# A change to a kernel

A Trainium2 kernel in raw Bass. Each change is traced through the code before it is run; then its result is given, and at the end why.

## The inputs

From the reference program:

~~~python
D_MODEL = 1024
BATCH = 1
SEQ = 1024
DEPTH = 1
HEAD_DIM = 64
Q_BLOCK = 128
NSA_HEADS = 8
NSA_KV = 1
NSA_GROUP = NSA_HEADS // NSA_KV
CMP_STRIDE = 16
CMP_LEN = 2 * CMP_STRIDE
CMP_HID = 256
SEL_BLOCK = 64
SEL_TOPK = 8
NSA_WINDOW = 512
SB_HEADS = 4
SWA_HEADS = 4
SWA_KV = 2
SWA_GROUP = SWA_HEADS // SWA_KV
SWA_WINDOW = 128
N_EXPERTS = 16
N_GROUPS = 4
EXPERTS_PER_GROUP = N_EXPERTS // N_GROUPS
TOP_K = 2
D_EXPERT = D_MODEL // 2
MOE_BLOCK = 512
N_BRANCH = 3
EPS = 1e-6
NEG = -1e30
BIG = 1e30
A_WIDTH = NSA_HEADS * HEAD_DIM
B_WIDTH = SB_HEADS * HEAD_DIM
C_WIDTH = SWA_HEADS * HEAD_DIM
IN_WIDTHS = (A_WIDTH, 6 * NSA_KV * HEAD_DIM, 3 * NSA_HEADS, 3 * B_WIDTH, C_WIDTH, 2 * SWA_KV * HEAD_DIM, N_BRANCH * D_MODEL)
N_IN = sum(IN_WIDTHS)
kernel_name = "hybrid_nsa_stickbreak_swa_moe"
f32 = jnp.float32
_drawn_inputs = setup_inputs
def setup_inputs(seed: int = 0) -> dict:
    key = jax.random.key(seed)
    ks = jax.random.split(key, 27)
    nrm = lambda k, shape, s: jax.random.normal(k, shape, f32) * s
    L, D, HD = DEPTH, D_MODEL, HEAD_DIM
    return {
        "x": nrm(ks[0], (BATCH, SEQ, D), 1.0),
        "c": nrm(ks[1], (BATCH, D), 1.0),
        "w_ada": nrm(ks[2], (L, D, 6 * D), 0.5 * D ** -0.5),
        "b_ada": nrm(ks[3], (L, 6 * D), 0.02),
        "g_norm_mix": 1.0 + nrm(ks[4], (L, D), 0.02),
        "g_norm_moe": 1.0 + nrm(ks[5], (L, D), 0.02),
        "w_in": nrm(ks[6], (L, D, N_IN), D ** -0.5),
        "cmp_pe_k": nrm(ks[7], (L, CMP_LEN, HD), 0.02),
        "cmp_w1_k": nrm(ks[8], (L, CMP_LEN * HD, CMP_HID), (CMP_LEN * HD) ** -0.5),
        "cmp_w2_k": nrm(ks[9], (L, CMP_HID, HD), CMP_HID ** -0.5),
        "cmp_pe_v": nrm(ks[10], (L, CMP_LEN, HD), 0.02),
        "cmp_w1_v": nrm(ks[11], (L, CMP_LEN * HD, CMP_HID), (CMP_LEN * HD) ** -0.5),
        "cmp_w2_v": nrm(ks[12], (L, CMP_HID, HD), CMP_HID ** -0.5),
        "nsa_q_gain": 1.0 + nrm(ks[13], (L, HD), 0.02),
        "nsa_k_gain": 1.0 + nrm(ks[14], (L, 3, HD), 0.02),
        "swa_q_gain": 1.0 + nrm(ks[15], (L, HD), 0.02),
        "swa_k_gain": 1.0 + nrm(ks[16], (L, HD), 0.02),
        "swa_sinks": nrm(ks[17], (L, SWA_HEADS), 1.0),
        "w_branch_a": nrm(ks[18], (L, A_WIDTH, D), A_WIDTH ** -0.5),
        "w_branch_b": nrm(ks[19], (L, B_WIDTH, D), B_WIDTH ** -0.5),
        "w_branch_c": nrm(ks[20], (L, C_WIDTH, D), C_WIDTH ** -0.5),
        "w_out": nrm(ks[21], (L, D, D), D ** -0.5),
        "w_router": nrm(ks[22], (D, N_EXPERTS), D ** -0.5),
        "router_bias": nrm(ks[23], (N_EXPERTS,), 0.01),
        "w_exp_gate": nrm(ks[24], (L, N_EXPERTS, D, D_EXPERT), D ** -0.5),
        "w_exp_up": nrm(ks[25], (L, N_EXPERTS, D, D_EXPERT), D ** -0.5),
        "w_exp_down": nrm(ks[26], (L, N_EXPERTS, D_EXPERT, D), D_EXPERT ** -0.5),
    }
def setup_inputs(seed=0):
    import zlib
    import numpy as np
    out = dict(_drawn_inputs(seed))
    spreads = {}
    factors = {'g_norm_mix': 6.001,
     'g_norm_moe': 2.734,
     'cmp_pe_k': 8.0,
     'cmp_w2_k': 2.855,
     'cmp_pe_v': 8.0,
     'nsa_q_gain': 8.0,
     'nsa_k_gain': 8.0,
     'swa_q_gain': 6.429,
     'swa_k_gain': 6.577,
     'swa_sinks': 187.451}
    for name, (base, spread) in spreads.items():
        noise = np.random.default_rng([zlib.crc32(name.encode()), seed]).standard_normal(out[name].shape)
        drawn = base * np.exp(spread * noise) if base else spread * noise
        out[name] = __import__('jax').numpy.asarray(drawn.astype(out[name].dtype))
    for name, factor in factors.items():
        out[name] = (out[name] * factor).astype(out[name].dtype)
    return out
~~~

## The kernel

This version passes the check below. Parts that the changes do not touch are left out, as marked.

~~~python
from contextlib import ExitStack
import numpy as np
import concourse.bass as bass
from concourse import mybir
ALU = mybir.AluOpType
ACT = mybir.ActivationFunctionType
AX = mybir.AxisListType
F32 = mybir.dt.float32
F32R = mybir.dt.float32r
BF16 = mybir.dt.bfloat16
I32 = mybir.dt.int32
U32 = mybir.dt.uint32
P = 128
BANK = 512
HD = 64
EPS = 1e-6
MASKED = -1e30
NSA_H, SB_H, SWA_H = 8, 4, 4
CMP_STRIDE, CMP_LEN, CMP_HID = 16, 32, 256
SEL_BLOCK, SEL_TOPK, NSA_WINDOW = 64, 8, 512
N_GROUPS = 4
ROW_POS, ROW_SEL, AUG = 64, 96, 112
GELU_C = 1.5957691216057308
FORCE, TAKEN, TAKEN_MIN = 1e30, 3e30, 2.5e30
SLOT = 4096
# ... lines 26 to 32 left out
        self.eng, self.sem, self.n = eng, sem, 0
# ... lines 34 to 38 left out
def hybrid_trunk(nc, x, c, w_ada, b_ada, g_norm_mix, g_norm_moe, w_in, cmp_pe_k, cmp_w1_k, cmp_w2_k, cmp_pe_v,
                 cmp_w1_v, cmp_w2_v, nsa_q_gain, nsa_k_gain, swa_q_gain, swa_k_gain, swa_sinks, w_branch_a,
                 w_branch_b, w_branch_c, w_out, w_router, router_bias, w_exp_gate, w_exp_up, w_exp_down, out):
    _, T, D = x.shape
    NT, NK = T // P, D // P
    NE, DE = w_exp_gate.shape[1], w_exp_gate.shape[3]
    A_W, B_W, C_W = NSA_H * HD, SB_H * HD, SWA_H * HD
    NC = T // CMP_STRIDE - 1
# ... lines 47 to 54 left out
    x2d = x.rearrange("b t d -> (b t) d")
    out2d = out.rearrange("b t d -> (b t) d")
# ... lines 57 to 59 left out
    with ctx:
        def sb(name, shape, dt=F32):
            return ctx.enter_context(nc.sbuf_tensor(name, shape, dt))
# ... lines 63 to 66 left out
        def sem(name):
            return ctx.enter_context(nc.semaphore(name))
        arena = [twice(f"arena{i}", [P, 2 * SLOT]) for i in range(3)]
        def part_of(i, a=0, b=SLOT, r=0):
            return arena[i // 2][r][:, i % 2 * SLOT + a:i % 2 * SLOT + b]
# ... lines 72 to 84 left out
        bc, bc_r = twice("bc", [P, 8 * T])
        qbT, kbT, qcT, kcT = (bc[:, 2 * T * i:2 * T * (i + 1)].rearrange("p (g t) -> p g t", g=2) for i in range(4))
        ga_bc, gm_bc = sb("ga_bc", [P, D]), sb("gm_bc", [P, D])
# ... lines 88 to 90 left out
        swa_bias = sb("swa_bias", [P, SWA_H, 2 * P])
# ... lines 92 to 104 left out
        psum = ctx.enter_context(nc.psum_tensor("psum", [P, 8, BANK], F32))
# ... lines 106 to 224 left out
        before = None
# ... lines 226 to 251 left out
                s["T"].append(slots[tile0]["cmp"])
# ... lines 253 to 331 left out
        GATE_BANK = psum[:, 3, :]
        gate_w = [part_of(0, i * NK * P, (i + 1) * NK * P).rearrange("p (k n) -> p k n", k=NK) for i in range(3)]
        z_stage = [part_of(0, 3 * NK * P + i * BANK, 3 * NK * P + (i + 1) * BANK) for i in range(2)]
        gate_in, branch_in = [sem(f"gate_in{i}") for i in range(3)], [sem(f"branch_in{i}") for i in range(2)]
        g_full, z_ok = sem("g_full"), sem("z_ok")
        z_out, z_in = [sem("z_out0"), sem("z_out1")], [sem("z_in0"), sem("z_in1")]
# ... lines 338 to 340 left out
        def branch_w(m):
            a = m % 4 * NK * P
            return part_of(4 + m // 4, a, a + NK * P).rearrange("p (k n) -> p k n", k=NK)
        def z_group(m):
            return part_of(2 + m % 2, 0, 6 * BANK)
        oT = heads[:, :].rearrange("p (n k t) -> p n k t", n=NT, k=NK)
        yT = bc[:, :].rearrange("p (k t) -> p k t", k=NK)
        x1 = heads[:, :].rearrange("p (n d) -> p n d", n=NT)
        gated = kv[:, 2 * BANK:3 * BANK]
        xr = [kv[:, (2 + i) * D:(3 + i) * D] for i in range(2)]
# ... lines 351 to 361 stand in the diff
            "out_full", "x1_ok", "x1_sq", "x1_rstd", "xn2_ok", "xn2_out", "xn2T_full", "h2T_act", "h2T_dve", "rt_full"))
        wr_in = sem("wr_in")
        mod_rows, mod_rows_act, x1_out = sem("mod_rows"), sem("mod_rows_act"), sem("x1_out")
        a2_bc, b2_bc = kv[:, 0:D], kv[:, D:2 * D]
        route = [kv[:, i * P:(i + 1) * P] for i in range(12)]
        r3 = [r.rearrange("p (n e) -> p n e", n=NT) for r in route]
        iota_e, iota_m = sb("iota_e", [P, NE]), sb("iota_m", [P, NT])
        chosen = sb("chosen", [P, P], BF16)
        ones_b, before_b = sb("ones_b", [P, P], BF16), sb("before_b", [P, P], BF16)
# ... lines 371 to 385 stand in the diff
        def w_raw(e, i):
            return part_of(3 * (e % 2) + i)
# ... lines 388 to 404 stand in the diff
        @block.sync
        def _(sp):
            def load(i):
# ... lines 408 to 417 left out
            for n in range(2):
                sp.dma_start(xt[n], x2d[n * P:(n + 1) * P, :]).then_inc(x_in[n], 16)
            for i in ORDER[0:5]:
                load(i)
            for n in range(2, NT):
                sp.dma_start(xt[n], x2d[n * P:(n + 1) * P, :]).then_inc(x_in[n], 16)
# ... lines 424 to 435 left out
            sp.dma_start(rbias[:, :], router_bias.partition_broadcast(P)).then_inc(wr_in, 16)
            for g in range(N_GATE):
                sp.wait_ge(z_ok, g + 1)
# ... lines 439 to 446 stand in the diff
                                 ).then_inc(branch_in[m // 4], 16)
            for i in range(2):
# ... lines 449 to 452 left out
            sp.wait_ge(t_full, n_g)
            sp.wait_ge(pv_done, n_v)
# ... lines 455 to 460 stand in the diff
            def load_expert(e, i):
                w = (wge, wue, wde)[i]
                sp.dma_start(as_k(w_raw(e, i), i), w[e]).then_inc(expert_w[3 * (e % 2) + i], 16)
            sp.wait_ge(mix_done, 3 * 2 * NK)
            for i in range(3):
                load_expert(1, i)
            load_expert(0, 2)
# ... lines 468 to 481 stand in the diff
            sp.wait_ge(dest_ok, 1)
            for e in range(2, NE):
                b_next = sp.value_load(plan_i[0:1, NE + e - 1:NE + e], min_val=1, max_val=N_BLK - 1)
                for i, read in enumerate((gate_full, up_full, y_full)):
# ... lines 486 to 500 stand in the diff
            one(pool.memset(ident[:, :], 0.0))
            one(pool.affine_select(out=ident[:, :], in_=ident[:, :], compare_op=ALU.not_equal, fill=1.0, base=0,
                                   pattern=[[-1, P]], channel_multiplier=1))
            one(pool.tensor_copy(identb[:, :], ident[:, :]))
            one(pool.memset(gain[ROW_POS:ROW_SEL, 0:1], 8.0))
            one(pool.memset(ones_f[:, :], 1.0))
# ... lines 507 to 513 left out
            pool.dma_start(ga_bc[:, :], b_ada[0, 2 * D:3 * D].partition_broadcast(P)).then_inc(gain_in, 16)
            pool.dma_start(gm_bias, b_ada[0, 5 * D:6 * D].partition_broadcast(P)).then_inc(gain_in, 16)
# ... lines 516 to 539 left out
            for t, base, step, mult in ((tri_causal, 0, -1, 1), (tri_low, -1, 1, -1), (tri_strict, -1, -1, 1)):
                one(pool.memset(t[:, :], 0.0))
                one(pool.affine_select(out=t[:, :], in_=t[:, :], compare_op=ALU.is_ge, fill=MASKED, base=base,
                                       pattern=[[step, P]], channel_multiplier=mult))
            one(pool.memset(stair[:, :], 0.0))
            one(pool.affine_select(out=stair[:, :], in_=stair[:, :], compare_op=ALU.is_ge, fill=MASKED,
                                   base=16 * 56 - (CMP_LEN - 1), pattern=[[-CMP_STRIDE, 120]], channel_multiplier=1))
            one(pool.iota(swa_bias[:, 0, :], pattern=[[-1, 2 * P]], base=P, channel_multiplier=1,
                          allow_small_or_imprecise_dtypes=True))
# ... lines 549 to 555 left out
            for k in (kwinT, kslcT):
                pos = k[ROW_POS:ROW_SEL, :]
                one(pool.iota(pos, pattern=[[1, T]], base=0, channel_multiplier=0, allow_small_or_imprecise_dtypes=True))
                one(pool.affine_select(out=pos, in_=pos, compare_op=ALU.is_equal, fill=0.0, base=0,
                                       pattern=[[0, T]], channel_multiplier=1))
            blocks = kslcT[ROW_SEL:AUG, :]
            one(pool.memset(blocks, 1.0))
            one(pool.affine_select(out=blocks, in_=blocks, compare_op=ALU.is_ge, fill=0.0, base=0,
                                   pattern=[[1, T]], channel_multiplier=-SEL_BLOCK))
            one(pool.affine_select(out=blocks, in_=blocks, compare_op=ALU.is_ge, fill=0.0, base=SEL_BLOCK - 1,
                                   pattern=[[-1, T]], channel_multiplier=SEL_BLOCK))
            cend = kcmpT[ROW_POS:ROW_SEL, :]
            one(pool.iota(cend, pattern=[[CMP_STRIDE, NC + 1]], base=CMP_LEN - 1, channel_multiplier=0,
                          allow_small_or_imprecise_dtypes=True))
            one(pool.affine_select(out=cend, in_=cend, compare_op=ALU.is_equal, fill=0.0, base=0,
                                   pattern=[[0, NC + 1]], channel_multiplier=1))
            one(pool.iota(force[:, :, :], pattern=[[-2, NT], [1, NSEL]], base=0, channel_multiplier=0,
                          allow_small_or_imprecise_dtypes=True))
            pool.iota(stp[:, 30:31], pattern=[[0, 1]], base=0, channel_multiplier=1,
                      allow_small_or_imprecise_dtypes=True).then_inc(tables, 1)
# ... lines 576 to 581 left out
            for m, r in enumerate(rides):
# ... lines 583 to 585 left out
                    pool.wait_ge(sb_arg, m)
                pool.tensor_scalar(zl[:, 0:w], zs[:, 0:w], 40.0, 0.0, ALU.subtract, ALU.max).then_inc(sb_sp, 1)
            one(pool.iota(iota_e[:, :], pattern=[[1, NE]], base=0, channel_multiplier=0,
# ... lines 589 to 632 stand in the diff
            act.wait_ge(rowsT, 1)
            act.wait_ge(cond_ok, 1)
            act.activation(cond[:, :], cols[:, 0:NK], ACT.Exp, scale=-1.0).then_inc(cond_e, 1)
# ... lines 636 to 709 left out
            for q, s in enumerate(slots):
                u = s["unit"]
                if u:
# ... lines 713 to 717 left out
                    col = {"win": 0, "slc": NSA_H, "swa": 2 * NSA_H}[k] + u["h"]
# ... lines 719 to 722 left out
                    act.activation(prob[q % 2][:, 0:w], src, ACT.Exp, bias=negm[:, q % 4:q % 4 + 1],
                                   accum_out=den[:, u["n"] % 2, col:col + 1]).then_inc(p_ok, 1)
# ... lines 725 to 741 left out
                if r:
# ... lines 743 to 745 left out
                    act.activation(zs[:, 0:w], score_buf(r)[:, 0:w], ACT.Copy).then_inc(sb_z, 1)
                g, ks = gate_steps(q)
                if NK - 1 in ks:
# ... lines 749 to 751 left out
                    act.activation(z_stage[g % 2], GATE_BANK, ACT.Copy).then_inc(z_ok, 1)
# ... lines 753 to 755 left out
            act.wait_ge(mix_done, 3 * 2 * NK)
            act.wait_ge(y_ok, 4 * NK)
            act.wait_ge(mod_rows, 1)
            act.activation(a2_bc.rearrange("p (a d) -> p a d", a=2), psum[:, 4:6, :], ACT.Copy).then_inc(mod_rows_act, 1)
            for n in range(NT + 1):
                if n < NT:
# ... lines 762 to 764 left out
                    act.activation(xr[n % 2], x1[:, n, :], ACT.Square, accum_out=st[:, SSX:SSX + 1]).then_inc(x1_sq, 1)
                if n:
                    act.wait_ge(xn2T_full, n)
                    act.activation(h2T[:, 4:8, :], psum[:, 5, :].rearrange("p (k t) -> p k t", k=4),
                                   ACT.Copy).then_inc(h2T_act, 1)
            act.wait_ge(rt_full, NT)
            act.activation(route[0], psum[:, 6, 0:P], ACT.Sigmoid).then_inc(score_ok, 1)
            def expert_weights_hi(e, b_e):
                for i, read in enumerate((gate_full, up_full, y_full)):
# ... lines 774 to 776 left out
                    for c in range(2):
                        cs = slice(c * SLOT // 2, (c + 1) * SLOT // 2)
                        act.activation(ew_hi[i][:, cs], w_raw(e, i)[:, cs], ACT.Copy).then_inc(w_hi_ok, 1)
            def expert_tokens_hi():
                for h in range(2):
# ... lines 782 to 801 stand in the diff
                if e:
                    expert_weights_hi(e, b_e)
                with act.Fori(b_e, b_next) as j:
                    expert_out_act(j)
                    act.wait_ge(gate_full, j + 2)
                    act.activation(silu_g, psum[:, 0, :], ACT.Silu).then_inc(silu_ok, 1)
                    act.wait_ge(aT_full, j * 2 + 1)
                    act.activation(aT_hi[:, 0:2, :], psum[:, 4, 0:2 * P].rearrange("p (k t) -> p k t", k=2),
                                   ACT.Copy).then_inc(aT_hi_ok, 1)
                    act.wait_ge(aT_full, j * 2 + 2)
                    act.activation(aT_hi[:, 2:4, :], psum[:, 7, 0:2 * P].rearrange("p (k t) -> p k t", k=2),
                                   ACT.Copy).then_inc(aT_hi_ok, 1)
# ... lines 814 to 822 stand in the diff
            dve.wait_ge(rowsT, 1)
            own(dve.tensor_copy(peT[:, :], psum[:, 7, P:P + CMP_LEN]))
            dve.tensor_copy(cols[:, :], psum[:, 7, 0:9 * NK]).then_inc(cond_ok, 1)
# ... lines 826 to 1115 left out
            for n in range(NT + 1):
                if n < NT:
                    dve.wait_ge(out_full, n + 1)
                    dve.wait_ge(xr_in[n % 2], 16 * (n // 2 + 1))
                    if n:
                        dve.wait_ge(xn2_ok, n)
# ... lines 1122 to 1124 left out
                    dve.tensor_tensor(x1[:, n, :], x1[:, n, :], xr[n % 2], ALU.add).then_inc(x1_ok, 1)
# ... lines 1126 to 1128 left out
                if n < NT:
# ... lines 1130 to 1135 left out
                    dve.tensor_tensor(xn2, xn2, b2_bc, ALU.add).then_inc(xn2_ok, 1)
            score, val, t_a, oh1, oh2, t_b = r3[0], r3[1], r3[2], r3[3], r3[4], r3[5]
            dve.wait_ge(routing_tables, 1)
            dve.wait_ge(wr_in, 32)
            dve.wait_ge(score_ok, 1)
# ... lines 1141 to 1155 left out
            def first_best(dst, src, tmp_, mx, w):
# ... lines 1157 to 1161 left out
                own(dve.tensor_tensor(dst, tmp_, b3(mx, w), ALU.is_equal))
            first_best(g3[4], g3[0], g3[1], red[0], N_GROUPS)
            own(dve.tensor_scalar(g_[4], g_[4], -MASKED, MASKED, ALU.mult, ALU.add))
            own(dve.tensor_tensor(v4, v4, g_[4].unsqueeze(2).to_broadcast([P, NG8, NE // N_GROUPS]), ALU.add))
            first_best(oh1, val, t_a, red[0], NE)
            own(dve.scalar_tensor_tensor(val, oh1, 2 * MASKED, val, ALU.mult, ALU.add))
            first_best(oh2, val, t_a, red[0], NE)
# ... lines 1169 to 1175 stand in the diff
            for n in range(1, NT):
                own(dve.tensor_tensor(run[:, n, :], run[:, n - 1, :], tot[:, n - 1, :], ALU.add))
            cnt = route[8][:, 64:64 + NE]
            own(dve.tensor_tensor(cnt, run[:, NT - 1, :], tot[:, NT - 1, :], ALU.add))
            t8 = route[2].rearrange("p (e m) -> p e m", e=NE)
            own(dve.tensor_tensor(t8, cnt.unsqueeze(2).to_broadcast([P, NE, NT]),
                                  iota_m[:, :].unsqueeze(1).to_broadcast([P, NE, NT]), ALU.is_gt))
            nb, base, last = plan_f[:, 0:NE], plan_f[:, NE:2 * NE], plan_f[:, 2 * NE:2 * NE + 1]
# ... lines 1184 to 1189 left out
            own(dve.tensor_copy(last, ends[:, NE - 1:NE]))
            own(dve.tensor_scalar(plan_f[:, 2 * NE + 1:2 * NE + 2], last, -1.0, float(N_BLK), ALU.mult, ALU.add))
            own(dve.tensor_copy(plan_i[:, :], plan_f[:, :]))
            own(dve.tensor_tensor(pos, pos, run, ALU.add))
            own(dve.scalar_tensor_tensor(pos, base.unsqueeze(1).to_broadcast([P, NT, NE]), float(P), pos,
                                         ALU.mult, ALU.add))
            for j, oh in enumerate((oh1, oh2)):
# ... lines 1197 to 1202 stand in the diff
            own(dve.tensor_tensor(red[1], w12[:, 0, :], w12[:, 1, :], ALU.add))
# ... lines 1204 to 1209 stand in the diff
                    dve.wait_ge(w_hi_ok, 6 * e + c + 1)
                    dve.tensor_tensor(ew_lo(e, i)[:, cs], w_raw(e, i)[:, cs], ew_hi[i][:, cs].bitcast(F32),
                                      ALU.subtract).then_inc(w_lo_ok, 1)
            def expert_tokens_lo(j):
                for h in range(2):
                    dve.wait_ge(xs_hi_ok, j * 2 + h + 1)
# ... lines 1216 to 1229 stand in the diff
                b_e, b_next = b_next, dve.value_load(plan_i[0:1, NE + e + 1:NE + e + 2], min_val=1, max_val=N_BLK - 1)
# ... lines 1231 to 1237 stand in the diff
                        cs = slice(c * 2 * P, (c + 1) * 2 * P)
                        dve.tensor_tensor(act_a[:, cs], silu_g[:, cs], psum[:, 1, cs], ALU.mult).then_inc(a_ok, 1)
                    for c in range(2):
                        dve.wait_ge(aT_hi_ok, j * 2 + c + 1)
                        ins = dve.tensor_tensor(aT_lo[:, 2 * c:2 * c + 2, :],
                                                psum[:, (4, 7)[c], 0:2 * P].rearrange("p (k t) -> p k t", k=2),
# ... lines 1244 to 1258 stand in the diff
                c = r % 4 * 4
                pe.wait_ge(ada_ok, r + 1)
                for j in range(4):
# ... lines 1262 to 1308 left out
            for s in range(4 * NT + 1):
                ch, n = divmod(s, NT)
                if s < 4 * NT:
# ... lines 1312 to 1320 left out
                    for k in range(NK):
                        mm = pe.matmul(psum[:, 4 + s % 3, 0:w], hT[:, k, n * P:(n + 1) * P],
# ... lines 1323 to 1473 left out
            def gate_matmuls(q):
                g, ks = gate_steps(q)
                t, hf = divmod(g, 2)
                for k in ks:
# ... lines 1478 to 1482 left out
                    mm = pe.matmul(GATE_BANK, gate_w[t % 3][:, k, :], hT[:, k, hf * BANK:(hf + 1) * BANK],
                                   start=(k == 0), stop=(k == NK - 1))
                    if k == NK - 1:
                        mm.then_inc(g_full, 1)
# ... lines 1487 to 1508 left out
            for r in range(3 * 2 * NK):
# ... lines 1510 to 1512 left out
                if r >= 4:
                    pe.wait_ge(mix_done, r - 3)
                k0, k1 = ((0, 4), (4, 6), (6, 8))[b]
                for k in range(k0, k1):
                    mm = pe.matmul(psum[:, 2 * (r % 4) + 1, :], branch_w(m)[:, k, :],
                                   oT[:, hf * 4:(hf + 1) * 4, k, :], start=(k == k0), stop=(k == k1 - 1))
                mm.then_inc(mix_full, 1)
            def router(n):
                for k in range(NK):
                    mm = pe.matmul(psum[:, 6, n * NE:(n + 1) * NE], h2T[:, k, :], wr[:, k, :],
                                   start=(k == 0), stop=(k == NK - 1))
                mm.then_inc(rt_full, 1)
            pe.wait_ge(y_ok, 4 * NK)
            for i, m in enumerate((mod_a2, mod_b2)):
                for k in range(NK):
                    mm = pe.matmul(psum[:, 4 + 2 * i + k // 4, (k % 4) * P:(k % 4 + 1) * P], m[:, k:k + 1].to_broadcast([P, P]),
                                   ident[:, :], start=True, stop=True)
            mm.then_inc(mod_rows, 1)
# ... lines 1531 to 1533 left out
            for n in range(NT + 2):
                if n < NT:
                    if n >= 2:
                        pe.wait_ge(x1_ok, n - 1)
                    for h in range(2):
                        for k in range(NK):
                            mm = pe.matmul(psum[:, 2 * (n % 2) + h, :], yT[:, k, n * P:(n + 1) * P],
# ... lines 1541 to 1551 stand in the diff
                    ins.then_inc(xn2T_full, 1)
            pe.wait_ge(h2T_act, NT)
            pe.wait_ge(h2T_dve, NT)
            router(NT - 1)
            pe.wait_ge(routing_tables, 1)
# ... lines 1557 to 1562 stand in the diff
                                       ident[:, :])
                ins.then_inc(full, 1)
            def project_tokens(i, e, w_hi, w_lo, full):
# ... lines 1566 to 1571 left out
                for k in range(NK):
                    if k % 4 == 0:
                        pe.wait_ge(w_lo_ok, c0 + k // 4 + 1)
                    mm = pe.matmul(out, xs_hi[:, k, :], w_lo[:, k, :], start=False, stop=(k == NK - 1))
                mm.then_inc(full, 1)
            pe.nop().then_inc(xsT_full, 1)
            pe.nop().then_inc(gate_full, 1)
            pe.nop().then_inc(up_full, 1)
            pe.nop().then_inc(y_full, 1)
            pe.wait_ge(xs_in, 16)
# ... lines 1582 to 1584 left out
            for e in range(NE):
                b_e, b_next = b_next, pe.value_load(plan_i[0:1, NE + e + 1:NE + e + 2], min_val=1, max_val=N_BLK - 1)
                hi, lo = [as_k(ew_hi[i], i) for i in range(3)], [as_k(ew_lo(e, i), i) for i in range(3)]
                with pe.Fori(b_e, b_next) as j:
                    pe.wait_ge(xs_lo_ok, j + 1)
                    pe.wait_ge(a_ok, j * 2 + 1)
                    project_tokens(0, e, hi[0], lo[0], gate_full)
                    project_tokens(1, e, hi[1], lo[1], up_full)
                    pe.wait_ge(xs_in, j * 16 + 32)
                    expert_tokens(0, xsT_half)
                    for c in range(2):
                        pe.wait_ge(a_ok, j * 2 + 2 + c)
                        for k in range(2):
                            ins = pe.transpose(psum[:, (4, 7)[c], k * P:(k + 1) * P],
# ... lines 1599 to 1606 stand in the diff
                            pe.wait_ge(aT_hi_ok, j * 2 + k // 2 + 1)
                        for h in range(2):
                            hs = slice(h * BANK, (h + 1) * BANK)
                            pe.matmul(psum[:, 5 + h, :], aT_hi[:, k, :], lo[2][:, k, hs], start=(k == 0), stop=False)
                            pe.matmul(psum[:, 5 + h, :], aT_hi[:, k, :], hi[2][:, k, hs], start=False, stop=False)
                    pe.wait_ge(aT_lo_ok, j + 1)
                    for k in range(4):
                        for h in range(2):
                            mm = pe.matmul(psum[:, 5 + h, :], aT_lo[:, k, :], hi[2][:, k, h * BANK:(h + 1) * BANK],
                                           start=False, stop=(k == 3))
                    mm.then_inc(y_full, 1)
def kernel(**inputs):
    import concourse.bacc as bacc
    from concourse.bass_utils import run_bass_kernel_spmd
    nc = bacc.Bacc("TRN2", target_bir_lowering=False, num_devices=1)
    arrays, args = {}, []
    for name in NAMES:
# ... lines 1624 to 1629 stand in the diff
~~~

## The check

Each version is built for the chip and then run in the instruction-level simulator with its race detector on. The run must end, and the outputs must be finite and agree with the reference within bounds. A version can fail by a data race, a semaphore race, a deadlock, NaN or inf, wrong values, a read of memory that it has not written, or a refusal by the build. The simulator fills memory that was never written with NaN and refuses most reads of bytes that still belong to an earlier tile.

## Change 1, to the kernel above

~~~diff
--- before.py
+++ after.py
@@ -351,11 +351,8 @@
         xn2, h2T = kv[:, 4 * D:5 * D], kv[:, 5 * D:6 * D].rearrange("p (k t) -> p k t", k=NK)
         wr, rbias = sb("wr", [P, NK, NE]), sb("rbias", [P, NE])
         N_BLK = 2 * T // P + NE
-        xn_dram = nc.dram_tensor("xn_dram", [T, D], F32, kind="Internal").ap()
-        x1_dram = nc.dram_tensor("x1_dram", [T, D], F32, kind="Internal").ap()
+        xn_dram = nc.dram_tensor("xn_dram", [T + P, D], F32, kind="Internal").ap()
         z_dram = nc.dram_tensor("z_dram", [NK, P, 6 * BANK], F32, kind="Internal").ap()
-        y_dram = nc.dram_tensor("y_dram", [(N_BLK + 1) * P, D], F32, kind="Internal").ap()
-        slot_tok = nc.dram_tensor("slot_tok", [(N_BLK + 2) * P, 1], U32, kind="Internal").ap()
         mix_full, sig_ok, mix_done, y_ok = (sem(s) for s in ("mix_full", "sig_ok", "mix_done", "y_ok"))
         xr_in = [sem("xr_in0"), sem("xr_in1")]
         out_full, x1_ok, x1_sq, x1_rstd, xn2_ok, xn2_out, xn2T_full, h2T_act, h2T_dve, rt_full = (sem(s) for s in (
@@ -371,15 +368,22 @@
         w12, dest_f = sb("w12", [P, 2, NT]), sb("dest_f", [P, 2, NT])
         dest = sb("dest", [P, 2, NT], U32)
         plan_f, plan_i = sb("plan_f", [P, 2 * NE + 2]), sb("plan_i", [P, 2 * NE + 2], I32)
-        tok_id, zero_u = sb("tok_id", [P, NT], U32), sb("zero_u", [P, N_BLK + 2], U32)
-        score_ok, chosen_ok, rank_full, dest_ok, table_zero, table_ok, routing_tables = (sem(s) for s in (
-            "score_ok", "chosen_ok", "rank_full", "dest_ok", "table_zero", "table_ok", "routing_tables"))
+        slot_idx, slot_w = sb("slot_idx", [P, N_BLK + 2], U32), sb("slot_w", [P, N_BLK + 2])
+        in_idx, out_idx, w_cur = sb("in_idx", [P, 1], U32), sb("out_idx", [P, 1], U32), sb("w_cur", [P, 1])
+        pb_u, pb_f = sb("pb_u", [P, 2, 2 * NT], U32), sb("pb_f", [P, 2, 2 * NT])
+        tok_less, spare_row = sb("tok_less", [P, 2 * NT]), sb("spare_row", [P, 1])
+        iota_p, iota_b = swa_bias[:, 0, 0:P], swa_bias[:, 1, 0:N_BLK]
+        hot_p = bc[:, 6 * D:8 * D].rearrange("p (a s) -> p a s", a=2 * NT)
+        hot_b, hot_t = (bc[:, 4 * D + i * BANK:4 * D + (i + 1) * BANK].rearrange("p (a b) -> p a b", a=2 * NT) for i in range(2))
+        score_ok, chosen_ok, rank_full, dest_ok, routing_tables = (sem(s) for s in (
+            "score_ok", "chosen_ok", "rank_full", "dest_ok", "routing_tables"))
+        hot_ok, hot_w_ok, slot_full, slot_w_full, slot_ok, slot_w_ok = (sem(s) for s in (
+            "hot_ok", "hot_w_ok", "slot_full", "slot_w_full", "slot_ok", "slot_w_ok"))
         xs = kv[:, 2 * D:3 * D]
         xs_hi, xs_lo = (kv_r[:, i * D:(i + 1) * D].rearrange("p (k t) -> p k t", k=NK) for i in (3, 4))
         aT_hi, aT_lo = (kv_r[:, 5 * D + i * BANK:5 * D + (i + 1) * BANK].rearrange("p (k t) -> p k t", k=4) for i in range(2))
         silu_g, act_a = bc[:, 4 * D:4 * D + BANK], bc[:, 4 * D + BANK:5 * D]
         y_sb = bc[:, 5 * D:6 * D]
-        idx = sb("idx", [P, 1], U32)
         ew_hi = [heads_r[:, 0:SLOT], heads_r[:, SLOT:2 * SLOT], bc_r[:, 0:SLOT]]
         def ew_lo(e, i):
             return part_of(3 * (e % 2) + i, r=1)
@@ -388,17 +392,14 @@
         def as_k(w, i):
             return w.rearrange("p (k n) -> p k n", k=(NK, NK, 4)[i])
         expert_w = [sem(f"expert_w{i}") for i in range(6)]
-        idx_in, xs_in, xsT_half, xsT_full, xs_hi_ok, xs_lo_ok = (sem(s) for s in (
-            "idx_in", "xs_in", "xsT_half", "xsT_full", "xs_hi_ok", "xs_lo_ok"))
+        xs_in, xsT_half, xsT_full, xs_hi_ok, xs_lo_ok = (sem(s) for s in (
+            "xs_in", "xsT_half", "xsT_full", "xs_hi_ok", "xs_lo_ok"))
         w_hi_ok, w_lo_ok = sem("w_hi_ok"), sem("w_lo_ok")
-        gate_full, up_full, silu_ok, a_ok, aT_full, aT_hi_ok, aT_lo_ok, y_full, y_act, y_dve, y_out = (
-            sem(s) for s in ("gate_full", "up_full", "silu_ok", "a_ok", "aT_full", "aT_hi_ok", "aT_lo_ok", "y_full", "y_act",
-                             "y_dve", "y_out"))
+        gate_full, up_full, silu_ok, a_ok, aT_full, aT_hi_ok, aT_lo_ok, y_full, y_scaled, y_gated, y_out = (
+            sem(s) for s in ("gate_full", "up_full", "silu_ok", "a_ok", "aT_full", "aT_hi_ok", "aT_lo_ok", "y_full", "y_scaled",
+                             "y_gated", "y_out"))
+        in_idx_ok, w_cur_ok, y_zero = sem("in_idx_ok"), sem("w_cur_ok"), sem("y_zero")
         wge, wue, wde = (w.rearrange("l e (k p) n -> (l e) p k n", p=P) for w in (w_exp_gate, w_exp_up, w_exp_down))
-        pair = [[part_of((2 * n + j) // 4, (2 * n + j) % 4 * D, ((2 * n + j) % 4 + 1) * D) for j in range(2)] for n in range(NT)]
-        res = [part_of(4 + n // 4, n % 4 * D, (n % 4 + 1) * D) for n in range(NT)]
-        pair_in, res_in = [sem(f"pair_in{n}") for n in range(NT)], [sem(f"res_in{i}") for i in range(4)]
-        scaled, comb_ok, out_st = sem("scaled"), sem("comb_ok"), sem("out_st")
         spare_out = sem("spare_out")
         pool_go, sp_go = sem("pool_go"), sem("sp_go")
         block = ctx.enter_context(nc.Block())
@@ -439,8 +440,9 @@
                 sp.dma_start(z_dram[g // 6, :, g % 6 * BANK:(g % 6 + 1) * BANK], z_stage[g % 2]).then_inc(z_out[g % 2], 16)
                 if g % 2 and g // 2 + 3 < N_GATE // 2:
                     load_gate(g // 2 + 3)
-                if g <= N_BLK:
-                    sp.dma_start(y_dram[g * P:(g + 1) * P, :], x2d[0:P, :]).then_inc(spare_out, 16)
+                if g == 0:
+                    sp.dma_start(xn_dram[T:T + P, :], x2d[0:P, :]).then_inc(spare_out, 16)
+                    sp.dma_start(out2d[T:T + P, :], x2d[0:P, :]).then_inc(spare_out, 16)
             for m in range(NK):
                 for w, k0, k1 in ((w_branch_a, 0, 4), (w_branch_b, 4, 6), (w_branch_c, 6, 8)):
                     sp.dma_start(branch_w(m)[:, k0:k1, :], w.rearrange("l (k p) n -> p (l k) n", p=P)[:, :, m * P:(m + 1) * P]
@@ -455,6 +457,8 @@
             load_z(0)
             load_z(1)
             load(L_OUT + 1)
+            for n in range(2):
+                sp.dma_start(xr[n], x2d[n * P:(n + 1) * P, :]).then_inc(xr_in[n], 16)
             for m in range(2, NK):
                 sp.wait_ge(mix_done, 6 * (m - 1))
                 load_z(m)
@@ -468,14 +472,14 @@
             for n in range(NT):
                 if n >= 2:
                     sp.wait_ge(xn2_ok, n - 1)
-                sp.dma_start(xr[n % 2], x2d[n * P:(n + 1) * P, :]).then_inc(xr_in[n % 2], 16)
+                    sp.dma_start(xr[n % 2], x2d[n * P:(n + 1) * P, :]).then_inc(xr_in[n % 2], 16)
                 if n:
                     sp.wait_ge(xn2_ok, n)
                     sp.dma_start(xn_dram[(n - 1) * P:n * P, :], xn2).then_inc(xn2_out, 16)
-                    sp.dma_start(x1_dram[(n - 1) * P:n * P, :], x1[:, n - 1, :]).then_inc(x1_out, 16)
+                    sp.dma_start(out2d[(n - 1) * P:n * P, :], x1[:, n - 1, :]).then_inc(x1_out, 16)
             sp.wait_ge(xn2_ok, NT)
             sp.dma_start(xn_dram[(NT - 1) * P:NT * P, :], xn2).then_inc(xn2_out, 16)
-            sp.dma_start(x1_dram[(NT - 1) * P:NT * P, :], x1[:, NT - 1, :]).then_inc(x1_out, 16)
+            sp.dma_start(out2d[(NT - 1) * P:NT * P, :], x1[:, NT - 1, :]).then_inc(x1_out, 16)
             wait_used(sp, L_OUT + 1)
             load_expert(0, 0)
             load_expert(0, 1)
@@ -486,15 +490,6 @@
                     sp.wait_ge(read, b_next + 1)
                     sp.nop().then_inc(sp_go, 1)
                     load_expert(e, i)
-            n_blk = sp.value_load(plan_i[0:1, 2 * NE:2 * NE + 1], min_val=NE, max_val=N_BLK - 1)
-            sp.wait_ge(y_full, n_blk + 1)
-            sp.nop().then_inc(sp_go, 1)
-            for n in range(NT):
-                sp.dma_start(res[n], x1_dram[n * P:(n + 1) * P, :]).then_inc(res_in[n // 2], 16)
-            for n in range(NT):
-                sp.wait_ge(comb_ok, n + 1)
-                sp.dma_start(out2d[n * P:(n + 1) * P, :], res[n]).then_inc(out_st, 16)
-            sp.wait_ge(out_st, 16 * NT)
         @block.gpsimd
         def _(pool):
             one = Chain(pool, pool_own)
@@ -589,44 +584,59 @@
                           allow_small_or_imprecise_dtypes=True))
             one(pool.iota(iota_m[:, :], pattern=[[P, NT]], base=0, channel_multiplier=0,
                           allow_small_or_imprecise_dtypes=True))
-            one(pool.iota(tok_id[:, :], pattern=[[P, NT]], base=0, channel_multiplier=1))
-            one(pool.memset(zero_u[:, :], 0))
+            one(pool.iota(slot_idx[:, :], pattern=[[0, N_BLK + 2]], base=T, channel_multiplier=1))
+            one(pool.memset(slot_w[:, :], 0.0))
+            one(pool.iota(tok_less[:, :].rearrange("p (j n) -> p j n", j=2), pattern=[[0, 2], [P, NT]], base=-T,
+                          channel_multiplier=1, allow_small_or_imprecise_dtypes=True))
+            one(pool.iota(spare_row[:, :], pattern=[[0, 1]], base=T, channel_multiplier=1,
+                          allow_small_or_imprecise_dtypes=True))
+            pool.wait_ge(mix_done, 1)
+            one(pool.iota(iota_p, pattern=[[1, P]], base=0, channel_multiplier=0, allow_small_or_imprecise_dtypes=True))
+            one(pool.iota(iota_b, pattern=[[1, N_BLK]], base=0, channel_multiplier=0, allow_small_or_imprecise_dtypes=True))
             one(pool.memset(ones_b[:, :], 1.0))
             one(pool.memset(before_b[:, :], 1.0))
             pool.affine_select(out=before_b[:, :], in_=before_b[:, :], compare_op=ALU.is_gt, fill=0.0, base=0,
                                pattern=[[1, P]], channel_multiplier=-1).then_inc(routing_tables, 1)
-            pool.dma_start(slot_tok.rearrange("(p j) o -> p (j o)", p=P), zero_u[:, :]).then_inc(table_zero, 16)
             for n in range(NT):
                 pool.wait_ge(x1_sq, n + 1)
                 one(pool.tensor_scalar(stp[:, 0:1], st[:, SSX:SSX + 1], 1.0 / D, EPS, ALU.mult, ALU.add))
                 pool.tensor_tensor(stp[:, 1:2], stp[:, 0:1], half[:, 0:1], ALU.pow).then_inc(x1_rstd, 1)
-            pool.wait_ge(table_zero, 16)
-            pool.wait_ge(dest_ok, 1)
-            for n in range(NT):
-                for j in range(2):
-                    pool.indirect_dma_start(slot_tok, bass.IndirectOffsetOnAxis(ap=dest[:, j, n:n + 1], axis=0),
-                                            tok_id[:, n:n + 1], None).then_inc(table_ok, 16)
-            pool.wait_ge(table_ok, 16 * 2 * NT)
+            pool.wait_ge(out_full, NT)
+            pool.memset(y_sb, 0.0).then_inc(y_zero, 1)
+            pool.wait_ge(y_zero, 1)
             pool.wait_ge(xn2_out, 16 * NT)
+            pool.wait_ge(x1_out, 16 * NT)
+            pool.wait_ge(spare_out, 32)
+            def gather(col):
+                pool.tensor_copy(in_idx[:, :], slot_idx[:, col]).then_inc(in_idx_ok, 1)
+            pool.wait_ge(slot_ok, 1)
+            gather(slice(2, 3))
+            pool.wait_ge(in_idx_ok, 1)
+            pool.indirect_dma_start(xs, None, xn_dram, bass.IndirectOffsetOnAxis(ap=in_idx[:, 0:1], axis=0)).then_inc(xs_in, 16)
             n_blk = pool.value_load(plan_i[0:1, 2 * NE:2 * NE + 1], min_val=NE, max_val=N_BLK - 1)
-            def load_list(j):
-                pool.dma_start(idx[:, :], slot_tok[bass.ds(j * P + P, P), :] if not isinstance(j, int) else slot_tok[P:2 * P, :]).then_inc(idx_in, 16)
-            load_list(0)
-            with pool.Fori(0, n_blk + 1) as j:
-                pool.wait_ge(idx_in, j * 16 + 16)
-                pool.wait_ge(xsT_full, j + 1)
+            def add_rows(j):
+                pool.wait_ge(y_scaled, j + 1)
+                pool.tensor_tensor(y_sb, y_sb, gm_bc[:, :], ALU.mult).then_inc(y_gated, 1)
+                pool.tensor_copy(out_idx[:, :], slot_idx[:, bass.ds(j, 1)]).then_inc(y_gated, 1)
+                pool.wait_ge(y_gated, j * 2 + 2)
                 pool.nop().then_inc(pool_go, 1)
-                pool.indirect_dma_start(xs, None, xn_dram, bass.IndirectOffsetOnAxis(ap=idx[:, 0:1], axis=0)
+                pool.indirect_dma_start(out2d, bass.IndirectOffsetOnAxis(ap=out_idx[:, 0:1], axis=0), y_sb, None,
+                                        compute_op=ALU.add).then_inc(y_out, 16)
+            with pool.Fori(0, n_blk) as j:
+                add_rows(j)
+                pool.wait_ge(xs_in, j * 16 + 16)
+                pool.wait_ge(xsT_full, j + 2)
+                gather(bass.ds(j + 3, 1))
+                pool.wait_ge(in_idx_ok, j + 2)
+                pool.nop().then_inc(pool_go, 1)
+                pool.indirect_dma_start(xs, None, xn_dram, bass.IndirectOffsetOnAxis(ap=in_idx[:, 0:1], axis=0)
                                         ).then_inc(xs_in, 16)
-                pool.wait_ge(xs_in, j * 16 + 16)
-                load_list(j + 1)
+                pool.wait_ge(y_out, j * 16 + 16)
+            add_rows(n_blk)
+            pool.wait_ge(y_out, n_blk * 16 + 16)
+            add_rows(n_blk + 1)
             pool.wait_ge(y_out, n_blk * 16 + 32)
             pool.nop().then_inc(pool_go, 1)
-            for n in range(NT):
-                for j in range(2):
-                    pool.indirect_dma_start(pair[n][j], None, y_dram,
-                                            bass.IndirectOffsetOnAxis(ap=dest[:, j, n:n + 1], axis=0)
-                                            ).then_inc(pair_in[n], 16)
         @block.scalar
         def _(act):
             own = Chain(act, act_own)
@@ -782,20 +792,20 @@
                     act.activation(xs_hi[:, 4 * h:4 * h + 4, :], psum[:, 2 + h, :].rearrange("p (k t) -> p k t", k=4),
                                    ACT.Copy).then_inc(xs_hi_ok, 1)
             def expert_out_act(j):
+                act.activation(w_cur[:, :], slot_w[:, bass.ds(j + 1, 1)], ACT.Copy).then_inc(w_cur_ok, 1)
+                act.wait_ge(w_cur_ok, j + 1)
                 act.wait_ge(y_full, j + 1)
                 act.wait_ge(y_out, j * 16 + 16)
-                act.activation(y_sb[:, BANK:D], psum[:, 6, :], ACT.Copy).then_inc(y_act, 1)
-                act.wait_ge(y_act, j + 1)
-                act.wait_ge(y_dve, j + 1)
-                act.dma_start(y_dram[bass.ds(j * P, P), :], y_sb).then_inc(y_out, 16)
+                act.activation(y_sb.rearrange("p (a d) -> p a d", a=2), psum[:, 5:7, :], ACT.Copy, scale=w_cur[:, 0:1]
+                               ).then_inc(y_scaled, 1)
             act.wait_ge(x1_out, 16 * NT)
             expert_weights_hi(0, None)
             act.wait_ge(xsT_full, 2)
             expert_tokens_hi()
             act.wait_ge(dest_ok, 1)
             n_blk = act.value_load(plan_i[0:1, 2 * NE:2 * NE + 1], min_val=NE, max_val=N_BLK - 1)
-            act.wait_ge(spare_out, 16 * (N_BLK + 1))
-            act.nop().then_inc(y_out, 16)
+            act.wait_ge(slot_w_ok, 1)
+            act.nop().then_inc(y_scaled, 1)
             b_next = 0
             for e in range(NE):
                 b_e, b_next = b_next, act.value_load(plan_i[0:1, NE + e + 1:NE + e + 2], min_val=1, max_val=N_BLK - 1)
@@ -814,9 +824,6 @@
                     act.wait_ge(xsT_full, j + 3)
                     expert_tokens_hi()
             expert_out_act(n_blk)
-            for n in range(NT):
-                act.wait_ge(pair_in[n], 32)
-                act.activation(pair[n][0], pair[n][0], ACT.Copy, scale=w12[:, 0, n:n + 1]).then_inc(scaled, 1)
         @block.vector
         def _(dve):
             own = Chain(dve, dve_own)
@@ -1169,7 +1176,7 @@
             dve.tensor_tensor(chosen[:, :].rearrange("p (n e) -> p n e", n=NT), oh1, oh2, ALU.add).then_inc(chosen_ok, 1)
             dve.wait_ge(rank_full, 1)
             pos, tot = r3[9], r3[10]
-            own(dve.tensor_scalar(route[9], psum[:, 7, 0:P], float(P), None, ALU.add))
+            own(dve.tensor_copy(route[9], psum[:, 7, 0:P]))
             own(dve.tensor_copy(route[10], psum[:, 7, P:2 * P]))
             run = r3[11]
             own(dve.memset(run[:, 0, :], 0.0))
@@ -1197,6 +1204,19 @@
                 own(dve.tensor_tensor(t_a, pos, oh, ALU.mult))
                 own(dve.tensor_reduce(dest_f[:, j, :], t_a, AX.X, ALU.add))
             dve.tensor_copy(dest[:, :, :], dest_f[:, :, :]).then_inc(dest_ok, 1)
+            dve.wait_ge(dest_ok, 1)
+            dest16 = dest[:, :, :].rearrange("p j n -> p (j n)")
+            own(dve.tensor_scalar(pb_u[:, 0, :], dest16, P - 1, None, ALU.bitwise_and))
+            own(dve.tensor_scalar(pb_u[:, 1, :], dest16, 7, None, ALU.logical_shift_right))
+            own(dve.tensor_copy(pb_f[:, :, :], pb_u[:, :, :]))
+            own(dve.tensor_tensor(hot_b, iota_b.unsqueeze(1).to_broadcast([P, 2 * NT, N_BLK]),
+                                  pb_f[:, 1, :].unsqueeze(2).to_broadcast([P, 2 * NT, N_BLK]), ALU.is_equal))
+            own(dve.tensor_tensor(tok_less[:, :], tok_less[:, :], pb_f[:, 0, :], ALU.subtract))
+            own(dve.tensor_tensor(hot_t, hot_b, tok_less[:, :].unsqueeze(2).to_broadcast([P, 2 * NT, N_BLK]), ALU.mult))
+            for i in range(2):
+                js = slice(i * NT, (i + 1) * NT)
+                dve.tensor_tensor(hot_p[:, js, :], iota_p.unsqueeze(1).to_broadcast([P, NT, P]),
+                                  pb_f[:, 0, js].unsqueeze(2).to_broadcast([P, NT, P]), ALU.is_equal).then_inc(hot_ok, 1)
             for j, oh in enumerate((oh1, oh2)):
                 own(dve.tensor_tensor(t_a, score, oh, ALU.mult))
                 own(dve.tensor_reduce(w12[:, j, :], t_a, AX.X, ALU.add))
@@ -1204,6 +1224,12 @@
             own(dve.reciprocal(red[1], red[1]))
             for j in range(2):
                 own(dve.tensor_tensor(w12[:, j, :], w12[:, j, :], red[1], ALU.mult))
+            dve.tensor_tensor(hot_b, hot_b, w12[:, :, :].rearrange("p j n -> p (j n)").unsqueeze(2).to_broadcast([P, 2 * NT, N_BLK]),
+                              ALU.mult).then_inc(hot_w_ok, 1)
+            dve.wait_ge(slot_full, 1)
+            dve.tensor_scalar(slot_idx[:, 2:N_BLK + 2], psum[:, 6, 0:N_BLK], spare_row[:, 0:1], None, ALU.add).then_inc(slot_ok, 1)
+            dve.wait_ge(slot_w_full, 1)
+            dve.tensor_copy(slot_w[:, 2:N_BLK + 2], psum[:, 6, N_BLK:2 * N_BLK]).then_inc(slot_w_ok, 1)
             def expert_weights_lo(e):
                 for c in range(6):
                     i, cs = c // 2, slice(c % 2 * SLOT // 2, (c % 2 + 1) * SLOT // 2)
@@ -1216,14 +1242,9 @@
                     ins = dve.tensor_tensor(xs_lo[:, 4 * h:4 * h + 4, :], psum[:, 2 + h, :].rearrange("p (k t) -> p k t", k=4),
                                             xs_hi[:, 4 * h:4 * h + 4, :].bitcast(F32), ALU.subtract)
                 ins.then_inc(xs_lo_ok, 1)
-            def expert_out_dve(j):
-                dve.wait_ge(y_full, j + 1)
-                dve.wait_ge(y_out, j * 16 + 16)
-                dve.tensor_copy(y_sb[:, 0:BANK], psum[:, 5, :]).then_inc(y_dve, 1)
             expert_weights_lo(0)
             expert_tokens_lo(0)
             dve.wait_ge(dest_ok, 1)
-            n_blk = dve.value_load(plan_i[0:1, 2 * NE:2 * NE + 1], min_val=NE, max_val=N_BLK - 1)
             dve.nop().then_inc(a_ok, 1)
             b_next = 0
             for e in range(NE):
@@ -1231,7 +1252,6 @@
                 if e:
                     expert_weights_lo(e)
                 with dve.Fori(b_e, b_next) as j:
-                    expert_out_dve(j)
                     dve.wait_ge(silu_ok, j + 1)
                     dve.wait_ge(up_full, j + 2)
                     for c in range(2):
@@ -1244,15 +1264,6 @@
                                                 aT_hi[:, 2 * c:2 * c + 2, :].bitcast(F32), ALU.subtract)
                     ins.then_inc(aT_lo_ok, 1)
                     expert_tokens_lo(j + 1)
-            expert_out_dve(n_blk)
-            for n in range(NT):
-                dve.wait_ge(pair_in[n], 32)
-                dve.wait_ge(scaled, n + 1)
-                dve.wait_ge(res_in[n // 2], 32)
-                y1, y2 = pair[n]
-                own(dve.scalar_tensor_tensor(y1, y2, w12[:, 1, n:n + 1], y1, ALU.mult, ALU.add))
-                own(dve.tensor_tensor(y1, y1, gm_bc[:, :], ALU.mult))
-                dve.tensor_tensor(res[n], res[n], y1, ALU.add).then_inc(comb_ok, 1)
         @block.tensor
         def _(pe):
             def ada_columns(r):
@@ -1541,11 +1552,11 @@
                                            slot(slot_of(L_OUT + h))[:, k, :], start=(k == 0), stop=(k == NK - 1))
                     mm.then_inc(out_full, 1)
                 if 1 <= n <= NT:
-                    pe.wait_ge(xn2_ok, n)
                     if n >= 2:
                         pe.wait_ge(h2T_act, n - 1)
                         pe.wait_ge(h2T_dve, n - 1)
                         router(n - 2)
+                    pe.wait_ge(xn2_ok, n)
                     for k in range(NK):
                         ins = pe.transpose(psum[:, 4 + k // 4, (k % 4) * P:(k % 4 + 1) * P], xn2[:, k * P:(k + 1) * P],
                                            ident[:, :])
@@ -1557,6 +1568,15 @@
             pe.wait_ge(chosen_ok, 1)
             pe.matmul(psum[:, 7, 0:P], before_b[:, :], chosen[:, :], start=True, stop=True)
             pe.matmul(psum[:, 7, P:2 * P], ones_b[:, :], chosen[:, :], start=True, stop=True).then_inc(rank_full, 1)
+            for a in range(2 * NT):
+                if a % NT == 0:
+                    pe.wait_ge(hot_ok, a // NT + 1)
+                mm = pe.matmul(psum[:, 6, 0:N_BLK], hot_p[:, a, :], hot_t[:, a, :], start=(a == 0), stop=(a == 2 * NT - 1))
+            mm.then_inc(slot_full, 1)
+            pe.wait_ge(hot_w_ok, 1)
+            for a in range(2 * NT):
+                mm = pe.matmul(psum[:, 6, N_BLK:2 * N_BLK], hot_p[:, a, :], hot_b[:, a, :], start=(a == 0), stop=(a == 2 * NT - 1))
+            mm.then_inc(slot_w_full, 1)
             def expert_tokens(half, full):
                 for k in range(4 * half, 4 * half + 4):
                     ins = pe.transpose(psum[:, 2 + half, (k % 4) * P:(k % 4 + 1) * P], xs[:, k * P:(k + 1) * P],
@@ -1599,8 +1619,7 @@
                                                act_a[:, (2 * c + k) * P:(2 * c + k + 1) * P], ident[:, :])
                         ins.then_inc(aT_full, 1)
                     expert_tokens(1, xsT_full)
-                    pe.wait_ge(y_act, j + 1)
-                    pe.wait_ge(y_dve, j + 1)
+                    pe.wait_ge(y_scaled, j + 2)
                     for k in range(4):
                         if k % 2 == 0:
                             pe.wait_ge(w_lo_ok, 6 * e + 5 + k // 2)
@@ -1624,6 +1643,7 @@
         a = np.ascontiguousarray(inputs[name])
         arrays[f"in_{name}_dram"] = a
         args.append(nc.dram_tensor(f"in_{name}_dram", a.shape, mybir.dt.from_np(a.dtype), kind="ExternalInput").ap())
-    args.append(nc.dram_tensor("out_0_dram", inputs["x"].shape, F32, kind="ExternalOutput").ap())
+    b, t, d = inputs["x"].shape
+    args.append(nc.dram_tensor("out_0_dram", (b, t + P, d), F32, kind="ExternalOutput").ap())
     hybrid_trunk(nc, *args)
-    return run_bass_kernel_spmd(nc, [arrays], core_ids=[0]).results[0]["out_0_dram"]
+    return np.ascontiguousarray(run_bass_kernel_spmd(nc, [arrays], core_ids=[0]).results[0]["out_0_dram"][:, :t])
~~~

### Trace

1. Hunks in order.
- DRAM: `xn_dram` grows to T+P rows; `x1_dram`, `y_dram` and `slot_tok` go.
- New SBUF: `slot_idx`, `slot_w` [P,34], `in_idx`, `out_idx`, `w_cur`, `pb_u`, `pb_f`, `tok_less`, `spare_row`. Aliases: `iota_p`, `iota_b` in `swa_bias`; `hot_p`, `hot_b`, `hot_t` in `bc`. Six new semaphores; `idx` goes.
- Semaphores `y_scaled`, `y_gated`, `in_idx_ok`, `w_cur_ok`, `y_zero` added; `pair` and `res` go.
- SP: two spare-row stores on `spare_out`; the first `xr` loads move earlier; `x1` goes to `out2d`; the final combine goes.
- Pool: new tables, a `y_sb` memset, a gather loop, a scatter-add into `out2d`.
- ACT: `expert_out_act` scales PSUM banks 5:7 into `y_sb`.
- DVE: `+P` dropped from `pos`; one-hot tables built; `slot_idx` and `slot_w` read from bank 6; `expert_out_dve` and the combine go.
- PE: `xn2_ok` wait moved; two matmul groups into bank 6; wait on `y_scaled`.
- Host: the output gets P extra rows.

2. Constants. T=1024, D=1024, NT=8, NE=16, N_BLK=32. `hot_b` is 512 columns split by `a=16`, so 32 per row, equal to N_BLK. `hot_p` is 2048 columns, 128 per row. The shapes agree. `spare_out` receives two increments of 16 and Pool waits for 32.

3. Bank 6, the new accesses. PE issues:
- group A, 16 matmuls into `psum[:, 6, 0:N_BLK]`, then `mm.then_inc(slot_full, 1)`;
- `pe.wait_ge(hot_w_ok, 1)`;
- group B, 16 matmuls into `psum[:, 6, N_BLK:2 * N_BLK]`, then `slot_w_full`.

DVE issues, in order, the instruction with `.then_inc(hot_w_ok, 1)`, then `dve.wait_ge(slot_full, 1)`, then `dve.tensor_scalar(slot_idx[:, 2:N_BLK + 2], psum[:, 6, 0:N_BLK], ...)`.

Is that read kept apart from group B's writes? PE enters group B on `hot_w_ok` alone, and DVE raises `hot_w_ok` before its read. DVE's read waits only on `slot_full`, which precedes group B. No PE wait on `slot_ok` stands between the groups. The read of columns 0:32 and the writes of columns 32:64 are therefore unordered. Both cover all 128 partitions of bank 6.

The Trainium skill, page "PSUM — Partial Sum Buffer", states that two engines on one bank and quadrant collide even at disjoint columns, that colliding reads return wrong data, and that the guard must be by bank rather than by address. PE's group B waits for `hot_w_ok` and DVE's read waits for `slot_full`, and neither wait orders one of the two against the other. This is a PSUM bank conflict that no line closes.

4. Written-bits in bank 6. Group A finishes before group B's `start=True`. That flag clears bits, not data, so columns 0:32 keep their values. Against the earlier sigmoid read of `psum[:, 6, 0:P]`: `score_ok` precedes DVE's `hot_ok`, which PE waits on. Ordered.

5. Earlier in time: the moved `xr` loads. They now follow `sp.wait_ge(t_full, n_g)` and `sp.wait_ge(pv_done, n_v)` rather than `mix_done, 48`. `xr[0]` is `kv[:, 2048:3072]` and `xr[1]` is `kv[:, 3072:4096]`. `gated` is `kv[:, 1024:1536]`, so the mix phase's printed buffer is disjoint. Other users of `kv` in the mix phase are left out. The count on `xr_in[n % 2]` is unchanged: 16 per load, with waits of 16, 32, 48 and 64.

6. `iota_p` and `iota_b` overwrite `swa_bias` after `pool.wait_ge(mix_done, 1)`. The attention readers of `swa_bias` are left out. DVE reads the iotas after `routing_tables`, which follows the `one(...)` chain. The wait on `mix_done` sits before the `x1_sq` loop, and `x1_sq` comes after the mix phase, so no cycle forms.

7. Aliases in `bc`. `yT` spans all of `bc` and is read by the `out_full` matmuls. The DVE writes of `hot_*` follow `rank_full`, which PE raises after those matmuls; matmuls complete in program order per the Trainium skill, page "TensorE: Matmul & The Clock Gate". `pool.memset(y_sb, 0.0)` waits on `out_full, NT`. `y_sb` (5D:6D) is disjoint from `hot_b`, `hot_t` (4D:5D) and `hot_p` (6D:8D). `silu_g` overlays `hot_b`. ACT writes it after `slot_w_ok`, which follows group B. `act_a` overlays `hot_t` and is written after DVE's `slot_full` wait.

8. Slot values. `tok_less` starts as token − T, then loses the slot's partition p. Group A yields token − T − p for a filled slot and 0 for an empty one. Adding `spare_row` (T + p) gives the token or the spare row T + p. Indices are unique within a column, as the scatter-add needs. Columns 0 and 1 keep T + p with weight 0; block b is column b + 2. The fp32 to uint32 write in `tensor_scalar` is of the kind `dest` already receives through `tensor_copy`; whether the builder accepts it on this instruction is not printed.

9. The output pipeline. `act.nop()` sets `y_scaled` to 1. `add_rows(0)` scatters zeros to column 0. `expert_out_act(j)` takes weight column j+1, which is block j−1, waits for `y_full` j+1 and `y_out` 16j+16, and raises `y_scaled` to j+2. `add_rows(j+1)` uses index column j+1, matching. At j=0 banks 5 and 6 hold earlier finite values, scaled by 0; ACT reads bank 6 after `slot_w_ok`, behind both DVE reads. PE's writes to banks 5 and 6 wait on `y_scaled, j + 2`. The last call, `expert_out_act(n_blk)`, gives n_blk+2, which `add_rows(n_blk + 1)` awaits. `y_out` ends at 16·n_blk+32. `y_gated` rises by 2 per call, matching `j * 2 + 2`.

10. Gathers. The prologue gathers column 2. Trip j waits on `xs_in` 16j+16 and `xsT_full` j+2 before rewriting `in_idx` and `xs`. For j=0, PE's prologue transposes raise `xsT_full` to 2 per ACT's wait; those lines are left out. PE trip j waits on `xs_in` 16j+32, supplied by Pool trip j, which needs `y_scaled` j+1 from ACT trip j−1. No cycle appears. The highest column is n_blk+2 ≤ 33, inside 34. `out_idx` is rewritten only after `y_out` of the previous scatter. Scatter-adds follow `x1_out` at 128 and `spare_out` at 32.

11. The moved `pe.wait_ge(xn2_ok, n)` still precedes the transposes of `xn2`; `router(n - 2)` reads only `h2T` and `wr`. The `h2T_act` and `h2T_dve` waits still precede it. The removed SP tail took the `out_st` wait; Pool's final `y_out` wait now covers the output.

12. Weighing. The counts, indices and aliases close on the printed lines. Build refusals of the dynamic slices or the accumulating indirect DMA are not shown by any printed line. The one fault certain on every schedule is step 3: DVE's read of bank 6 columns 0:32 has no order against PE's group B in the same bank. It lies before the expert loop, so it would be met first. The forecast is a data race, as a PSUM bank conflict.

Verdict before the run: it fails with a data race (chance of passing: 17 in 100).

### Result

The version failed with a data race.

~~~text
PsumBankConflict: PSUM bank conflict (core 0): DVE READ(psum) and the earlier PE WRITE(psum) both use PSUM bank 6, partitions 0-31, and nothing orders them: the earlier instruction is PE instruction #3562 and engine DVE is only synchronized with PE instructions through #3553.
Prior Instruction I-12851 :  PE Matmult out=[dt.float32@psum_set+3104:[[4096, 128], [1, 32]]] in=[dt.float32@bc_set+4352:[[8192, 128], [1, 32]], dt.float32@bc_set+7168:[[8192, 128], [1, 128]]] start_tensor_calc=False stop_tensor_calc=False tile_size=(128, 128) tile_position=(0, 0) 
Current Instruction I-6887 : DVE TensorScalarPtr wait:S[slot_full]>=1 out=[dt.uint32@slot_idx_set+2:[[34, 128], [1, 32]]] in=[dt.float32@psum_set+3072:[[4096, 128], [1, 32]], dt.float32@spare_row_set:[[1, 128], [1, 1]]] op0=AluOpType.add reverse0=False op1=AluOpType.bypass reverse1=False apply_transpose=False is_tensor_scalar_addr=False is_scalar_tensor_tensor=False is_tensor_tensor_scan=False negate_second_output=False  update:S[slot_ok]++1
~~~

## Trying a fix

Step 3 found this fault. The DVE read at offset 3072 is the `slot_idx` read; PE #3562, output offset 3104 and `start_tensor_calc=False`, is group B's `a=8` matmul, beyond #3553, the last PE instruction DVE is synchronized with. PE must wait for `slot_ok`.

~~~diff
--- before.py
+++ after.py
@@ -1575,4 +1575,5 @@
             mm.then_inc(slot_full, 1)
             pe.wait_ge(hot_w_ok, 1)
+            pe.wait_ge(slot_ok, 1)
             for a in range(2 * NT):
                 mm = pe.matmul(psum[:, 6, N_BLK:2 * N_BLK], hot_p[:, a, :], hot_b[:, a, :], start=(a == 0), stop=(a == 2 * NT - 1))
~~~

DVE raises `slot_ok` when its read completes, so every group B write follows it. That read needs only `slot_full` from group A, and DVE waits for `slot_w_full` afterwards, so no cycle forms. `slot_ok` still rises once, and Pool's wait for it is unchanged. The later ACT read follows `slot_w_ok`. The remaining risk is a hidden fault in the expert loop, the scatter-adds or the final values; the printed counts agree, which favours a pass. Chance of passing: 76 in 100.

The patched version passed the check.

The run confirms that the added wait removes the conflict and that no later fault shows in the simulator; the patched version was not run on a chip. The patch cures the fault: group B cannot write bank 6 until DVE has read `slot_idx`'s source. Without the added PE wait, moving `dve.wait_ge(slot_w_full, 1)` above the `slot_idx` read would order the pair too; both together would deadlock.

## Why change 1 failed

The rule comes from the Trainium skill, page "PSUM — Partial Sum Buffer": two engines in one bank and quadrant collide even at disjoint columns. By that page, an overlap on a chip raises a collision error and can give the reader wrong data, here row indices; not run on a chip. Before the change neither group existed: bank 6 held the router's output until ACT's sigmoid, and PE's expert output waited for `y_act` and `y_dve`.

The trace in hindsight. The trace reached the real cause, and step 3 decided it.

Steps 5, 6 and 10 rested partly on left-out lines (other users of `kv`, readers of `swa_bias`, the PE prologue transposes), and step 8 left the uint32 write open. The failing version was built and reached that instruction, so the builder accepts it. The patched version differs only in one PE wait, so the other doubts close in the simulator; on a chip they are not run. The trace named no second fault, and the patched run showed none.

To carry over. When a change adds a second matmul group beside a first in the same PSUM bank and quadrant, check whether another engine's read of the first result is ordered against the second group's writes; disjoint columns do not separate them.
